# A change to a kernel

A Trainium2 kernel in raw Bass. Each change is traced through the code before it is run; then its result is given, and at the end why.

## The inputs

From the reference program:

~~~python
D_MODEL = 1024
BATCH = 1
SEQ = 128
DEPTH = 2
DEC_BATCH = 1
DEC_SEQ = 128
PAST_LEN = 128
GRID_W = 64
MIX_WIDTH = D_MODEL
HEAD_DIM = 64
ATT_WIDTH = MIX_WIDTH // 2
N_ATT_HEADS = ATT_WIDTH // HEAD_DIM
N_KV_HEADS = N_ATT_HEADS // 4
ML_WIDTH = MIX_WIDTH - ATT_WIDTH
N_ML_HEADS = 4
ML_HEAD_DIM = ML_WIDTH // N_ML_HEADS
MLSTM_CHUNK = 64
Q_BLOCK = 128
ROPE_BASE = 10000.0
N_EXPERTS = 16
N_EXPERT_GROUPS = 4
EXPERTS_PER_GROUP = N_EXPERTS // N_EXPERT_GROUPS
TOP_K = 2
D_EXPERT = 512
EPS = 1e-6
IN_WIDTHS = (ATT_WIDTH, N_KV_HEADS * HEAD_DIM, N_KV_HEADS * HEAD_DIM,
             ML_WIDTH, ML_WIDTH, ML_WIDTH, ML_WIDTH, 2 * N_ML_HEADS, 2 * N_ML_HEADS)
D_IN = sum(IN_WIDTHS)
kernel_name = 'hybrid_mlstm_gqa_grouped_moe_diffusion_step'
_drawn_inputs = setup_inputs
def setup_inputs(seed: int = 0) -> dict:
    key = jax.random.key(seed)
    ks = jax.random.split(key, 26)
    nrm = lambda k, shape, s=1.0: jax.random.normal(k, shape, jnp.float32) * s
    L = DEPTH
    return {
        'x_prompt': nrm(ks[0], (BATCH, SEQ, D_MODEL)),
        'x_sample': nrm(ks[1], (DEC_BATCH, DEC_SEQ, D_MODEL)),
        'c': nrm(ks[2], (DEC_BATCH, D_MODEL)),
        'cache_k': nrm(ks[3], (DEC_BATCH, L, PAST_LEN, N_KV_HEADS, HEAD_DIM)),
        'cache_v': nrm(ks[4], (DEC_BATCH, L, PAST_LEN, N_KV_HEADS, HEAD_DIM)),
        'state_C': nrm(ks[5], (DEC_BATCH, L, 2, N_ML_HEADS, ML_HEAD_DIM, ML_HEAD_DIM), 0.3),
        'state_n': nrm(ks[6], (DEC_BATCH, L, 2, N_ML_HEADS, ML_HEAD_DIM), 0.3),
        'state_m': nrm(ks[7], (DEC_BATCH, L, 2, N_ML_HEADS), 0.5),
        'c_ctx': nrm(ks[8], (D_MODEL,)),
        'w_mod': nrm(ks[9], (L, D_MODEL, 6 * D_MODEL), 0.5 * D_MODEL ** -0.5),
        'b_mod': nrm(ks[10], (L, 6 * D_MODEL), 0.02),
        'g_mix': 1.0 + nrm(ks[11], (L, D_MODEL), 0.1),
        'g_ffn': 1.0 + nrm(ks[12], (L, D_MODEL), 0.1),
        'w_in': nrm(ks[13], (L, D_MODEL, D_IN), D_MODEL ** -0.5),
        'b_igate': nrm(ks[14], (L, 2, N_ML_HEADS), 0.1),
        'b_fgate': jnp.linspace(3.0, 6.0, N_ML_HEADS, dtype=jnp.float32) + nrm(ks[15], (L, 2, N_ML_HEADS), 0.1),
        'g_q': 1.0 + nrm(ks[16], (L, HEAD_DIM), 0.1),
        'g_k': 1.0 + nrm(ks[17], (L, HEAD_DIM), 0.1),
        'g_mh': 1.0 + nrm(ks[18], (L, ML_WIDTH), 0.1),
        'w_out': nrm(ks[19], (L, MIX_WIDTH, D_MODEL), MIX_WIDTH ** -0.5),
        'w_router': nrm(ks[20], (D_MODEL, N_EXPERTS), D_MODEL ** -0.5),
        'b_router': nrm(ks[21], (N_EXPERTS,), 0.01),
        'w_e_gate': nrm(ks[22], (L, N_EXPERTS, D_MODEL, D_EXPERT), D_MODEL ** -0.5),
        'w_e_up': nrm(ks[23], (L, N_EXPERTS, D_MODEL, D_EXPERT), D_MODEL ** -0.5),
        'w_e_down': nrm(ks[24], (L, N_EXPERTS, D_EXPERT, D_MODEL), D_EXPERT ** -0.5),
    }
def setup_inputs(seed=0):
    import zlib
    import numpy as np
    out = dict(_drawn_inputs(seed))
    spreads = {}
    factors = {'g_q': 5.595, 'state_m': 2.681}
    for name, (base, spread) in spreads.items():
        noise = np.random.default_rng([zlib.crc32(name.encode()), seed]).standard_normal(out[name].shape)
        drawn = base * np.exp(spread * noise) if base else spread * noise
        out[name] = __import__('jax').numpy.asarray(drawn.astype(out[name].dtype))
    for name, factor in factors.items():
        out[name] = (out[name] * factor).astype(out[name].dtype)
    return out
~~~

## The kernel

This version passes the check below. Parts that the changes do not touch are left out, as marked.

~~~python
from collections import deque
from contextlib import ExitStack
import numpy as np
import concourse.bass as bass
from concourse import mybir
F32 = mybir.dt.float32
I32 = mybir.dt.int32
BF16 = mybir.dt.bfloat16
ALU = mybir.AluOpType
ACT = mybir.ActivationFunctionType
AX_X = mybir.AxisListType.X
P = 128
D = 1024
KD = D // P
DEPTH = 2
NB = 2
# ... lines 17 to 21 left out
MH = 4
MD = 128
# ... lines 24 to 52 left out
XR_STEPS, HA_STEPS, HV_STEPS, HP_STEPS = 6, 18, 8, 6
R_LOG, R_E, R_SEL, R_T, R_IN2, R_W, R_GS, R_MASK, R_G, R_POS, R_X = range(11)
def shape_constants():
# ... lines 56 to 66 left out
    out[:, C_IOTA:C_IOTA + P] = t[None, :] + 1
    out[:, C_TIE:C_TIE + 16] = np.where(np.arange(4)[None, :] < np.arange(4)[:, None], np.float32(0.0),
                                        np.finfo(np.float32).tiny).reshape(1, 16)
    for q in range(4):
        for e in range(NG):
            i, d, h = e // 8, e // 4 % 2, e % 4
            out[32 * q + e, C_SELG + 64 * i + 32 * d + h] = 1.0
            out[32 * q + e, C_SELR + e] = 1.0
    return out
SECTION_CHUNKS = {(l, s): (16 * s, 16) for l in range(DEPTH) for s in range(3)}
SECTION_CHUNKS[1, 2], SECTION_CHUNKS[1, 3] = (32, 8), (40, 8)
def section_slots(l, s):
# ... lines 79 to 91 stand in the diff
    plan = {}
    def put(key, bank, signalled=True):
        plan[key] = (bank, uses[bank], fulls[bank])
        uses[bank] += 1
        fulls[bank] += signalled
    for l in range(DEPTH):
        put(("rows", l), 6)
    for r in range(4):
        put(("x", r), r)
    put(("modrow", 0, 0), 7)
    put(("modcol", 0, 0), 7)
    for l in range(DEPTH):
        rot = [0]
        def turn(key):
            put((key, l), rot[0] % 4)
            rot[0] += 1
        put((("ssq1part", 0), l), 5 if l == 0 else 1)
        put((("ssq1", 0), l), 6 if l == 0 else 3)
        put((("ssq1part", 1), l), 4)
        put((("ssq1", 1), l), 5)
        put(("gates", l), 4)
# ... lines 113 to 121 stand in the diff
            put((("mrow", d, 0), l), 4 + 2 * d)
            put((("mrow", d, 1), l), 5 + 2 * d)
        for b in range(NB):
            turn(("mkT", b))
        for b in range(NB):
            turn(("ST", b))
        at = [0]
        def att(key):
            put((key, l), 4 + at[0] % 3)
            at[0] += 1
        for k in ("qT1", "kT1", "qT0", "kT0", "s10", "s11", "s12", "s13", "s00", "s01",
                  "p10", "p11", "p12", "p13", "p00", "p01", "o10", "o11", "o00", "o01", "oT1", "oT0"):
            att(k)
        for b in range(NB):
            for h in range(MH):
                if b == 1:
                    turn(("inter", h))
                turn(("num", b, h))
        for h in range(MH):
            turn(("C", h))
        turn("nT")
        for b in range(NB):
            turn(("mlT", b))
        for sec in later_sections(l):
            put(("modrow", *sec), 7)
            put(("modcol", *sec), 7)
        for i in range(4):
            turn(("mix", i))
        put(("shiftdot", l), 5)
        put(("ssq2", l), 6)
        for b in range(NB):
            put((("logits", b), l), 4 + b)
        for i in range(4):
            turn(("tok", i))
        put(("router", l), 6)
        put(("pos", l), 6)
        for i, bank in enumerate((0, 3, 1, 2)):
            put((("gather", 0, i), l), bank)
        for i in range(4):
# ... lines 161 to 175 left out
PROJ = {"mk": (1280, 512), "mq": (768, 512), "mv": (1792, 512), "aq": (0, 512), "akv": (512, 256),
        "mo": (2304, 512)}
def weight_plan():
    order = deque(range(RING))
    last, uses = {}, {}
    plan = {}
    def put(key):
        slot = order.popleft()
        plan[key] = (slot, uses.get(slot, 0), last.get(slot))
        uses[slot] = uses.get(slot, 0) + 1
        last[slot] = key
        order.append(slot)
    for i in range(section_slots(0, 0)):
        put(("mod", 0, 0, i))
    for l in range(DEPTH):
# ... lines 191 to 198 stand in the diff
            put(("out", l, i))
        for i in range(section_slots(*last_section(l))):
            put(("mod", *last_section(l), i))
        order = list(order)
        order = deque([*order[:l], *BESIDE, OVER, *order[l:]])
        for p in range(PAIRS):
            for i in range(6):
                put(("expert", l, p, i))
        order = deque(slot for slot in order if slot < RING)
    return plan
def build(nc, t):
    banks, weights = bank_plan(), weight_plan()
    with ExitStack() as ctx:
        def sem(name):
            return ctx.enter_context(nc.semaphore(name))
        def sb(name, shape, dt=F32, where=ctx):
            return where.enter_context(nc.sbuf_tensor(name, shape, dt))
# ... lines 216 to 222 left out
        cols = sb("cols", [P, DEPTH, ROWS_L])
        modc = sb("modc", [P, 2, MODC, NB])
        amp = sb("amp", [P, 2, 2, KD, NB])
        wg = sb("wg", [P, DEPTH * KD * NG + 16])
        wr = sb("wr", [P, KD, E])
        gbc = sb("gbc", [64, DEPTH, 2])
        gqk = sb("gqk", [P, DEPTH, 2, HD])
        brt = sb("brt", [P, E])
        m0 = sb("m0", [64, DEPTH, NB])
# ... lines 232 to 243 left out
        mnew = sb("mnew", [64, DEPTH])
        sdot = sb("sdot", [NB, E])
        zeros = sb("zeros", [P, 1], BF16)
        count_i = sb("count_i", [P, DEPTH], I32)
        hT = sb("hT", [P, KD, TOK])
        ident = cst[:, C_ID:C_ID + P]
        keep = cst[:, C_KEEP:C_KEEP + 2 * P].rearrange("p (d t) -> p d t", d=2)
        with ExitStack() as mixer:
            work = sb("work", [P, NB * MH * 2 * (MD + 1)], where=mixer)
            qk = sb("qk", [P, NB, QW], where=mixer)
            qkr = sb("qkr", [P, NB, QW], where=mixer)
            mk = sb("mk", [P, NB, ML], where=mixer)
# ... lines 256 to 264 stand in the diff
            pT1 = sb("pT1", [P, 4, 2, 2, P], where=mixer)
            W = sb("W", [P, 2, MH, NB, P], where=mixer)
            lone = sb("lone", [P, 64], where=mixer)
# ... lines 268 to 274 stand in the diff
        scans = prob[0:64, 8 * P:18 * P].rearrange("p (b q t) -> p b q t", b=NB, q=5)
        gl = prob[:, 18 * P:20 * P]
        on = qkr[:, :, 0:NQ * HD]
        inter_s = hT.ap().rearrange("p k t -> p (k t)")[:, MH * TOK:MH * TOK + 6 * (MD + 1)].rearrange("p (n d e) -> p n d e", n=3, d=2)
        with ExitStack() as experts:
            over = sb("over", [P, KD * WB], where=experts)
            lists = sb("lists", [P, KD, TOK], where=experts)
            xe = sb("xe", [P, KD, 4 * PLACES], where=experts)
            ex = sb("ex", [P, F], where=experts)
            hid = sb("hid", [P, KF, P], where=experts)
            ye = sb("ye", [P, NB, D], where=experts)
            rt = sb("rt", [P, 11, 32], where=experts)
            beside = sb("beside", [P, len(BESIDE), KD * WB], where=experts)
# ... lines 288 to 304 left out
        rowsin = prob[0:ROWS_L, 0:DEPTH * P].rearrange("p (l c) -> p l c", l=DEPTH)
# ... lines 306 to 316 left out
        names = ("ones_set cond_exp cond_silu mod_ready square_a square_v xr_ready h_a h_v h_p gate_plus awr_ready sdot_ready log1p scan_diff scan_exp "
# ... lines 318 to 320 left out
        (ones_set, cond_exp, cond_silu, mod_ready, square_a, square_v, xr_ready, h_a, h_v, h_p, gate_plus, awr_ready, sdot_ready, log1p, scan_diff, scan_exp,
# ... lines 322 to 324 left out
        (spill_turn, spill_landed, spill_pick, spill_gathered, spill_in, spill_hidden, spill_exp, spill_silu,
         spill_act, spill_turned, spill_cols, spill_down, spill_back) = (
            [sem(f"{n}{l}") for l in range(DEPTH)] for n in (
# ... lines 328 to 342 left out
        def mod_row(l, s):
            n = section_slots(l, s)
            return ring[:, weights["mod", l, s, n - 1][0], 0:n * P]
# ... lines 346 to 372 left out
        def squares_before(l, which):
            return 8 * l + 4 * which - (l > 0 and which == 1)
# ... lines 375 to 382 left out
        def _(sp):
# ... lines 384 to 394 left out
            def was_read(key):
                if key[0] == "mod":
# ... lines 397 to 401 left out
                    else:
                        full(sp, ("modcol", ml, ms))
# ... lines 404 to 409 left out
            def load_section(l, s, *which):
                first, chunks = SECTION_CHUNKS[l, s]
                n = section_slots(l, s)
                k = KD // n
                for i in which or range(n):
                    load(("mod", l, s, i), w_mod[l, :, k * i:k * (i + 1), first * P:(first + chunks) * P], k=k)
# ... lines 416 to 420 left out
                    taken(sp, ("x", 0), ("x", 1), ("x", 2), ("x", 3))
                dst = ring[:, slot, 0:KD * width].rearrange("p (k n) -> p k n", k=k)
                sp.dma_start(dst, src).then_inc(slot_landed[slot], 16)
            sp.dma_start(condr[:, 0, :], t["c_ctx"].rearrange("(p k) -> p k", k=KD)).then_inc(cond_in, 16)
            sp.dma_start(condr[:, 1, :], t["c"][0].rearrange("(p k) -> p k", k=KD)).then_inc(cond_in, 16)
            load_section(0, 0, 0)
            sp.dma_start(cst[:, 0:P], t["constants"][:, 0:P]).then_inc(const_in, 16)
            for b, name in enumerate(("x_prompt", "x_sample")):
                sp.dma_start(xtok[:, b, :], t[name][0]).then_inc(x_in, 16)
            load_section(0, 0, 1, 2, 3)
            for l in range(DEPTH):
# ... lines 432 to 439 stand in the diff
                load_section(*last_section(l))
                blocks = (w_gate, w_gate, w_up, w_up, w_down, w_down)
                for p in range(PAIRS):
                    parts = 2 if p == PAIRS - 1 else 1
                    for i, w in enumerate(blocks):
                        slot, _, last = weights["expert", l, p, i]
                        if last is not None:
                            was_read(last)
                        if last is None or last[1] < l:
                            if slot in BESIDE:
                                full(sp, ("o01", l))
# ... lines 451 to 484 left out
        def _(pe):
# ... lines 486 to 496 left out
            def section_rows(l, s, *which):
                n = section_slots(l, s)
                width, rows_in_slot = n * P, KD // n
                if 0 in which:
                    begin(("modrow", l, s))
                bank = ps[banks["modrow", l, s][0]]
                for i in which:
                    w = landed(("mod", l, s, i)).rearrange("p (k n) -> p k n", k=rows_in_slot)
# ... lines 505 to 511 left out
                    else:
                        done(("modrow", l, s), mm)
            def section_columns(l, s):
                taken(pe, ("modrow", l, s))
                bank = begin(("modcol", l, s))
                for j in range(section_slots(l, s)):
                    mm = pe.transpose(bank[:, j * P:(j + 1) * P], mod_row(l, s)[:, j * P:(j + 1) * P], ident)
                done(("modcol", l, s), mm)
# ... lines 520 to 565 left out
            pe.wait_ge(rows_in, 16 * ROW_LOADS * DEPTH)
            for l in range(DEPTH):
# ... lines 568 to 577 left out
            def section_sums(l, s):
                bank = begin(("modrow", l, s))
                pe.wait_ge(sum_step, SUM_STEPS * (l + 1))
                for b in range(NB):
                    for g in range(4):
                        mm = pe.matmul(bank[32 * g:32 * g + 32, :], lone[:, 31 - b:63 - b], modsum[b][:, g * 512:(g + 1) * 512],
                                       start=(b == 0), stop=(b == NB - 1))
                done(("modrow", l, s), mm)
            for l in range(DEPTH):
# ... lines 587 to 596 left out
                if l == 0:
# ... lines 598 to 600 left out
                    section_columns(0, 0)
# ... lines 602 to 606 left out
                def project(g, which=range(NB), fresh=False):
                    _, width = PROJ[g]
                    w = landed((g, l))[:, 0:KD * width].rearrange("p (k n) -> p k n", k=KD)
                    for b in which:
                        bank = begin(((g, b), l))
                        for k in range(KD):
                            if fresh:
                                ready, n = (h_v, HV_STEPS) if k % 2 else (h_a, HA_STEPS)
# ... lines 615 to 620 left out
                def project_turned(g, which):
                    w = landed((g, l)).rearrange("p (k n) -> p k n", k=KD)
                    for i in which:
# ... lines 624 to 630 left out
                def gates():
# ... lines 632 to 634 left out
                    pe.wait_ge(h_a, HA_STEPS * l + 8)
                    pe.wait_ge(h_v, HV_STEPS * l + 8)
# ... lines 637 to 659 left out
                            begin((("mrow", d, i), l))
                        for j in range(2):
                            for d in range(2):
                                key, r, q = (("mrow", d, i), l), 32 * d + 2 * i + j, slice(32 * d, 32 * d + 32)
                                mm = pe.matmul(ps[banks[key][0]][:, j * TOK:(j + 1) * TOK], ident[q, r:r + 1].broadcast_to([32, P]),
                                               scans[q, :, 0, :], start=True, stop=True)
                                if j == 1:
                                    done(key, mm)
                project("mk", fresh=True)
                project_turned("mq", (0,))
                gates()
                project_turned("mq", (1,))
# ... lines 672 to 683 stand in the diff
                    for h in range(MH):
                        mm = pe.transpose(bank[:, h * P:(h + 1) * P], mk[:, b, h * MD:(h + 1) * MD], ident)
                    done((("mkT", b), l), mm)
                def filling(*which):
                    for n in which:
                        at = (0, 2, 4, 5) if l == 0 else (0, 4)
                        if n in at:
                            section_rows(l, 2, at.index(n))
                filling(0)
                for b in range(NB):
                    bank = begin((("ST", b), l))
                    taken(pe, (("mkT", b), l), (("mq", 0), l), (("mq", 1), l))
                    for h in range(MH):
                        mm = pe.matmul(bank[:, h * P:(h + 1) * P], mkT[:, b, h, :], mqT[:, b, h, :],
                                       start=True, stop=True)
                    done((("ST", b), l), mm)
                filling(1, 2)
                pe.wait_ge(layer_in, 16 * LAYER_LOADS * (l + 1))
                for b in (1, 0):
                    bank = begin((f"qT{b}", l))
# ... lines 704 to 706 left out
                    done((f"qT{b}", l), mm)
# ... lines 708 to 735 left out
                        mm = pe.transpose(bank[:, j * P:(j + 1) * P], on[:, b, j * P:(j + 1) * P], ident)
                    done((f"oT{b}", l), mm)
                def cross_scores(i):
                    bank = begin((f"s1{i}", l))
                    par, g = i % 2, i // 2
                    for j in range(2):
                        mm = pe.matmul(bank[:, j * TOK:(j + 1) * TOK], qT[64 * par:64 * par + 64, 1, 2 * g + j, :],
                                       kT1[64 * par:64 * par + 64, g, :], start=True, stop=True)
                    done((f"s1{i}", l), mm)
                taken(pe, (("mv", 0), l), (("mv", 1), l), (("ST", 0), l))
                for h in range(MH):
                    own(0, h)
# ... lines 748 to 753 stand in the diff
                    carried(h)
                    own(1, h)
                cross_scores(3)
                taken(pe, ("qT0", l), ("kT0", l))
                for par in range(2):
                    bank = begin((f"s0{par}", l))
                    for j in range(4):
                        mm = pe.matmul(bank[:, j * P:(j + 1) * P], qT[64 * par:64 * par + 64, 0, j, :],
                                       kT0[64 * par:64 * par + 64, j // 2, :], start=True, stop=True)
                    done((f"s0{par}", l), mm)
                filling(4)
                for i in range(4):
# ... lines 766 to 782 left out
                taken(pe, (("akv", 0), l), (("akv", 1), l))
                for g in range(NKV):
                    bank = begin((f"o1{g}", l))
                    taken(pe, (f"p1{2 * g}", l), (f"p1{2 * g + 1}", l))
                    for n in range(4):
                        j, par = n // 2, n % 2
                        for kb in range(2):
                            v = cv[:, g, :] if kb == 0 else vx[:, 1, g, :]
                            mm = pe.matmul(bank[:, n * (HD + 1):(n + 1) * (HD + 1)], pT1[:, 2 * g + par, j, kb, :], v,
# ... lines 792 to 825 left out
                for i in range(4):
# ... lines 827 to 836 left out
                    if i == 0:
                        section_columns(l, 2)
# ... lines 839 to 855 left out
                def token_rows(i):
# ... lines 857 to 860 left out
                    if i != 2:
                        pe.wait_ge(h_a, HA_STEPS * l + 8 + (4, 8, None, 10)[i])
# ... lines 863 to 867 left out
                if l + 1 < DEPTH:
# ... lines 869 to 872 left out
                if l + 1 < DEPTH:
# ... lines 874 to 887 left out
                section_columns(*fill)
                warm((("scat", 0), l), 3)
                def gather(q, *which):
                    for i in which:
# ... lines 892 to 1050 left out
            for r in range(4):
                b, half = r % 2, r // 2
                taken(pe, (("y", 2 * b + half), DEPTH - 1))
# ... lines 1054 to 1058 left out
        def _(act):
            note, settle, step = stepper(act, act_step)
            act.preload_act_table_set("natural_log_exp_and_others")
            for l in range(DEPTH):
# ... lines 1063 to 1075 left out
            def section_row(l, s):
                key = ("modrow", l, s)
                bank = full(act, key)
                act.activation(mod_row(l, s), bank[:, 0:section_slots(l, s) * P], ACT.Copy).then_inc(free(key), 1)
# ... lines 1080 to 1103 left out
            def modulate(l, which, square, b, ks):
                for k in ks:
                    act.activation((h2 if which else hT)[:, k, b * P:(b + 1) * P], square[:, k, b * P:(b + 1) * P], ACT.Identity,
                                   scale=amp[:, l % 2, which, k, b:b + 1],
                                   bias=modc[:, l % 2, 3 * KD * which + k, b:b + 1]).then_inc(h_a, 1)
            for l in range(DEPTH):
# ... lines 1110 to 1123 left out
                if l == 0:
                    part_in(l, 1)
                    root_in(l, 1)
                    section_row(0, 0)
# ... lines 1128 to 1149 left out
                step(act.activation(rows[:, 2, :, :], rows[:, 1, :, :], ACT.Abs))
                step(act.activation(rows[:, 2, :, :], rows[:, 2, :, :], ACT.Exp, scale=-1.0))
                act.activation(rows[:, 2, :, :], rows[:, 2, :, :], ACT.Ln, bias=1.0).then_inc(log1p, 1)
                act.wait_ge(scan_diff, l + 1)
                for b in range(NB):
                    ins = act.activation(scans[:, b, 2:5, :], scans[:, b, 2:5, :], ACT.Exp)
                ins.then_inc(scan_exp, 1)
                for b in range(NB):
                    key = (("mv", b), l)
                    bank = full(act, key)
                    act.activation(mv[:, b, :, 0:MD], bank[:, :].rearrange("p (h e) -> p h e", h=MH), ACT.Copy).then_inc(free(key), 1)
                for b in range(NB):
# ... lines 1162 to 1168 stand in the diff
                decay(0)
                decay(1)
                act.wait_ge(qk_ssq, l + 1)
                power(qk_r[:, :, :], qk_r[:, :, :], HD).then_inc(qk_rstd, 1)
                for b in range(NB):
                    key = (("mo", b), l)
                    bank = full(act, key)
                    act.activation(og[:, b, :], bank[:, :], ACT.Exp, scale=-1.0).then_inc(free(key), 1)
                for b in range(NB):
                    key = (("mkT", b), l)
                    bank = full(act, key)
                    act.activation(mkT[:, b, :, :].rearrange("p h t -> p (h t)"), bank[:, :], ACT.Copy).then_inc(free(key), 1)
                for b in (1, 0):
                    key = (f"qT{b}", l)
                    bank = full(act, key)
                    act.activation(qT[:, b, :, :].rearrange("p h t -> p (h t)"), bank[:, :], ACT.Copy).then_inc(free(key), 1)
                def exponent(i):
                    key = (f"s1{i}", l) if i < 4 else (f"s0{i - 4}", l)
                    bank = full(act, key)
                    act.wait_ge(score_max, 6 * l + i + 1)
                    for j, n in enumerate(heads_of(i)):
                        width = 512 // len(heads_of(i))
                        c = j * width
                        ins = act.activation(prob[:, i * 512 + c:i * 512 + c + width], bank[:, c:c + width], ACT.Exp,
                                             bias=peaks[:, int(i < 4), n:n + 1])
                    ins.then_inc(free(key), 1)
# ... lines 1195 to 1200 stand in the diff
                    act.activation(num[:, 0, h, :, :].rearrange("p d e -> p (d e)"), bank[:, 0:2 * (MD + 1)],
                                   ACT.Copy).then_inc(free(key), 1)
                def carry(h):
                    key = (("inter", h), l)
                    bank = full(act, key)
                    if h == 3:
                        taken(act, (("num", 1, 0), l))
                    for d in range(2):
                        ins = act.activation(inter_s[:, h % 3, d, :], bank[:, d * (MD + 1):(d + 1) * (MD + 1)], ACT.Copy,
                                             scale=qc[:, 1, 1, d * MH + h:d * MH + h + 1])
                    ins.then_inc(free(key), 1)
                for i in range(3):
# ... lines 1213 to 1217 left out
                spread(("p10", l), pT1[:, 0, :, :, :].rearrange("p j k t -> p (j k t)"))
                spread(("p12", l), pT1[:, 2, :, :, :].rearrange("p j k t -> p (j k t)"))
# ... lines 1220 to 1245 left out
                section_row(l, 2)
# ... lines 1247 to 1260 left out
                section_row(*last_section(l))
# ... lines 1262 to 1266 left out
                def pick_out(q, *which):
                    for i in which:
# ... lines 1269 to 1308 left out
        def _(dve):
# ... lines 1310 to 1316 left out
            dve.memset(wg[:, DEPTH * KD * NG:], 0.0).then_inc(ones_set, 1)
# ... lines 1318 to 1323 left out
            for l in range(DEPTH):
                bank = full(dve, ("rows", l))
                dve.tensor_copy(cols[:, l, :], bank[:, 0:ROWS_L]).then_inc(free(("rows", l)), 1)
            taken(dve, ("rows", DEPTH - 1))
            def modulation_columns(l, s):
                key = ("modcol", l, s)
                bank = full(dve, key)
                first, chunks = SECTION_CHUNKS[l, s]
                span, n = slice(first, first + chunks), section_slots(l, s)
                dve.tensor_tensor(modc[:, l % 2, span, :].rearrange("p (g j) b -> p g j b", g=4),
                                  bank[:, 0:n * P].rearrange("p (j g r) -> p g j r", j=n, g=4)[:, :, :, 0:NB],
                                  per_col(cols[:, l, span].rearrange("p (g j) -> p g j", g=4), NB),
                                  ALU.add).then_inc(free(key), 1)
                taken(dve, key)
                if s in (0, 2):
                    which, scale, g = (0, KD, A_GMIX) if s == 0 else (1, 4 * KD, A_GFFN)
                    dve.scalar_tensor_tensor(amp[:, l % 2, which, :, :], modc[:, l % 2, scale:scale + KD, :], 1.0,
                                             per_col(cols[:, l, g:g + KD], NB), ALU.add, ALU.mult).then_inc(mod_ready, 1)
# ... lines 1342 to 1344 left out
            def modulate(l, square, b, ks):
                for k in ks:
                    dve.tensor_scalar(hT[:, k, b * P:(b + 1) * P], square[:, k, b * P:(b + 1) * P],
                                      amp[:, l % 2, 0, k, b:b + 1], modc[:, l % 2, k, b:b + 1],
                                      ALU.mult, ALU.add).then_inc(h_v, 1)
            def normalise(l):
# ... lines 1351 to 1358 left out
                if l == 0:
                    modulation_columns(0, 0)
# ... lines 1361 to 1367 left out
            def residual(l, name, gate, which=range(4)):
                for i in which:
# ... lines 1370 to 1376 left out
                                                           x, ALU.mult, ALU.add)
                    ins.then_inc(free(key), 1)
            def add_experts(l):
                for i in range(4) if l + 1 < DEPTH else (0, 2, 1, 3):
                    key = (("y", i), l)
                    bank = full(dve, key)
                    for j in range(4):
                        dj, c = 4 * (i % 2) + j, i // 2
                        x = xT[:, dj, c * P:(c + 1) * P]
                        ins = dve.scalar_tensor_tensor(x, bank[:, j * P:(j + 1) * P], modc[:, l % 2, 5 * KD + dj, c:c + 1], x,
                                                       ALU.mult, ALU.add)
                    ins.then_inc(free(key), 1)
# ... lines 1389 to 1395 stand in the diff
                        w = slot_space(slot).rearrange("p (k n) -> p k n", k=2)
                        for k in (2 * i, 2 * i + 1):
                            for b in range(NB):
                                if k > 0:
                                    dve.wait_ge(sum_step, SUM_STEPS * l + NB * k + b - 1)
                                one = cT[:, NB * k + b:NB * k + b + 1]
                                if k == 0:
                                    ins = dve.tensor_scalar(modsum[b], w[:, k % 2, :], one, None, ALU.mult)
# ... lines 1404 to 1414 stand in the diff
                    step(dve.tensor_scalar(gqk[:, :, 0, :], gqk[:, :, 0, :], HD ** -0.5, None, ALU.mult))
                dve.wait_ge(log1p, l + 1)
                step(dve.scalar_tensor_tensor(rows[:, 1, :, :], rows[:, 1, :, :], 0.0, rows[:, 2, :, :], ALU.min, ALU.subtract))
                for b in range(NB):
                    for d in range(2):
                        q, way = slice(32 * d, 32 * d + 32), slice(None, None, 1 - 2 * d)
                        note(dve.tensor_tensor_scan(rows[q, 3, b, way], ones[q, :], rows[q, 1, b, way], 0.0,
                                                         ALU.mult, ALU.add))
                settle()
                step(dve.tensor_tensor(scans[:, :, 1, :], rows[:, 0, :, :], rows[:, 3, :, :], ALU.subtract))
                for b in range(NB):
                    for d in range(2):
# ... lines 1427 to 1432 left out
                    note(dve.scalar_tensor_tensor(scans[:, b, 3, :], rows[:, 3, b, :], -1.0, scans[:, b, 0, :],
                                                       ALU.mult, ALU.subtract))
                    for d in range(2):
                        q, last = slice(32 * d, 32 * d + 32), (P - 1) * (1 - d)
                        dve.tensor_scalar(scans[q, b, 4, :], scans[q, b, 1, :], scans[q, b, 0, last:last + 1], None, ALU.subtract)
                settle()
                for d in range(2):
                    q, last = slice(32 * d, 32 * d + 32), (P - 1) * (1 - d)
                    ins = dve.tensor_scalar(mnew[q, l:l + 1], scans[q, 0, 3, last:last + 1], -1.0, None, ALU.mult)
                ins.then_inc(scan_diff, 1)
                for i in range(2):
                    key = (("mq", i), l)
# ... lines 1445 to 1451 stand in the diff
                                bank[:, :].rearrange("p (n d c) -> p n d c", n=8, d=2)[:, :, :, 0:MH]).then_inc(free(key), 1)
                taken(dve, key)
                def gaps(d):
                    for i in range(2):
                        key = (("mrow", d, i), l)
                        bank = full(dve, key)
                        for j in range(2):
                            for b in range(NB):
                                h, c = 2 * i + j, j * TOK + b * P
                                ins = dve.tensor_scalar(W[:, d, h, b, :], bank[:, c:c + P], qc[:, b, 0, d * MH + h:d * MH + h + 1],
# ... lines 1462 to 1467 stand in the diff
                    dve.tensor_copy(qk[:, b, NQ * HD:], bank[:, 0:NKV * HD])
# ... lines 1469 to 1475 stand in the diff
                ins.then_inc(qk_ssq, 1)
                dve.wait_ge(qk_rstd, l + 1)
                for b in range(NB):
                    heads = qkr[:, b, :].rearrange("p (h d) -> p h d", d=HD)
                    note(dve.tensor_tensor(heads, qk[:, b, :].rearrange("p (h d) -> p h d", d=HD),
                                           per_col(qk_r[:, b, :], HD), ALU.mult))
                settle()
                for b in range(NB):
                    heads = qkr[:, b, :].rearrange("p (h d) -> p h d", d=HD)
                    dve.tensor_tensor(heads[:, 0:NQ, :], heads[:, 0:NQ, :], repeat(gqk[:, l, 0, :], NQ), ALU.mult)
                    ins = dve.tensor_tensor(heads[:, NQ:, :], heads[:, NQ:, :], repeat(gqk[:, l, 1, :], NKV), ALU.mult)
# ... lines 1487 to 1490 left out
                turned = work[:, 0:QW].rearrange("p (h d) -> p h d", d=HD)
                direct = work[:, QW:2 * QW].rearrange("p (h d) -> p h d", d=HD)
                dve.tensor_tensor(direct, heads, repeat(cst[:, C_COS:C_COS + HD], NQ + NKV), ALU.mult)
                pieces = [a.rearrange("p h (r s i) -> p h r s i", r=2, s=2) for a in (turned, heads)]
                sin = cst[:, C_SIN:C_SIN + HD].rearrange("p (r s i) -> p r s i", r=2, s=2)
                for r in range(2):
                    for half in range(2):
                        ins = dve.tensor_tensor(pieces[0][:, :, r, half, :], pieces[1][:, :, r, 1 - half, :],
                                                repeat(sin[:, r, half, :], NQ + NKV), ALU.mult)
                step(ins)
                dve.tensor_tensor(heads, direct, turned, ALU.add).then_inc(qk_ready, 1)
                def open_gate(b, lo, hi):
                    dve.wait_ge(gate_plus, NB * l + b + 1)
                    note(dve.reciprocal(og[:, b, lo:hi], og[:, b, lo:hi]))
                open_gate(0, 0, ML)
                dve.wait_ge(decay_ready, 2 * (l + 1))
                for b in range(NB):
                    key = (("ST", b), l)
                    bank = full(dve, key)
                    for d in range(2):
                        ins = dve.tensor_tensor(W[:, d, :, b, :], bank[:, :].rearrange("p (h t) -> p h t", h=MH),
                                                W[:, d, :, b, :], ALU.mult)
                    ins.then_inc(free(key), 1)
                def divisors(b):
                    den = num[:, b, :, :, MD]
                    step(dve.scalar_tensor_tensor(dn[:, b, :, :], den, -1.0, den, ALU.mult, ALU.max))
                    step(dve.tensor_tensor(dn[:, b, :, :], dn[:, b, :, :], qc[:, b, 2, :].rearrange("p (d h) -> p h d", d=2), ALU.max))
                    step(dve.reciprocal(dn[:, b, :, :], dn[:, b, :, :]))
# ... lines 1519 to 1528 left out
                def score_peaks(*which):
                    for i in which:
# ... lines 1531 to 1538 left out
                    dve.tensor_copy(dst, bank[:, 0:dst.shape[1]]).then_inc(free(key), 1)
                def attended(b):
                    for g in range(NKV):
                        key = (f"o{b}{g}", l)
                        o = full(dve, key)[:, 0:4 * (HD + 1)].rearrange("p (n d) -> p n d", n=4)
                        share = shares[:, b, 4 * g:4 * g + 4]
                        step(dve.reciprocal(share, o[:, :, HD]))
                        dve.tensor_tensor(on[:, b, 4 * g * HD:4 * (g + 1) * HD].rearrange("p (n d) -> p n d", n=4), o[:, :, 0:HD],
                                          per_col(share, HD), ALU.mult).then_inc(free(key), 1)
                dve.wait_ge(layer_in, 16 * LAYER_LOADS * (l + 1))
                dve.tensor_copy(C0[:, :, MD:MD + 1], cols[:, l, A_N0:ROWS_L].unsqueeze(2)).then_inc(c0_ready, 1)
                spread(("kT1", l), kT1[:, :, :].rearrange("p g t -> p (g t)"))
# ... lines 1551 to 1556 stand in the diff
                joined(1)
                taken(dve, (("num", 0, MH - 1), l))
                divisors(0)
                spread(("p11", l), pT1[:, 1, :, :, :].rearrange("p j k t -> p (j k t)"))
                spread(("p13", l), pT1[:, 3, :, :, :].rearrange("p j k t -> p (j k t)"))
                spread(("p01", l), pT0[:, 1, :, :].rearrange("p j t -> p (j t)"))
                heads_out(0).then_inc(head_sum, 1)
                joined(2)
                joined(3)
                taken(dve, (("num", 1, MH - 1), l))
                divisors(1)
                heads_out(1).then_inc(head_sum, 1)
# ... lines 1569 to 1587 left out
                modulation_columns(l, 2)
# ... lines 1589 to 1663 left out
                modulation_columns(*last_section(l))
# ... lines 1665 to 1733 left out
        def _(pool):
# ... lines 1735 to 1746 left out
            for l in range(DEPTH):
# ... lines 1748 to 1762 left out
            for l in range(DEPTH):
                if l == 0:
                    pool.wait_ge(gate_in, 16 * GATE_LOADS)
                for b in range(NB):
                    taken(pool, (("aq", b), l), (("akv", b), l))
# ... lines 1768 to 1783 left out
                if l + 1 < DEPTH:
# ... lines 1785 to 1811 left out
            pool.wait_ge(kv_out, 32 * DEPTH)
# ... lines 1813 to 1815 left out
_OUTS = [("y_prompt", (1, P, D)), ("y_sample", (1, P, D)), ("new_cache_k", (1, DEPTH, P, NKV, HD)),
         ("new_cache_v", (1, DEPTH, P, NKV, HD)), ("new_state_C", (1, DEPTH, 2, MH, MD, MD)),
         ("new_state_n", (1, DEPTH, 2, MH, MD)), ("new_state_m", (1, DEPTH, 2, MH))]
# ... lines 1819 to 1832 left out
~~~

## The check

Each version is built for the chip and then run in the instruction-level simulator with its race detector on. The run must end, and the outputs must be finite and agree with the reference within bounds. A version can fail by a data race, a semaphore race, a deadlock, NaN or inf, wrong values, a read of memory that it has not written, or a refusal by the build. The simulator fills memory that was never written with NaN and refuses most reads of bytes that still belong to an earlier tile. The race detector takes semaphore waits and drains, with what follows from them, as order. Queue order serves between TensorE's matmuls and transposes, except in the row-tile case below; on another engine it does not order a compute instruction's write after an earlier compute instruction's read, whatever the distance. It also counts as data races, when nothing orders them, two engines on one PSUM bank and 32-partition quadrant, reads included; two matmuls from different row tiles of one tiling mode into one bank and quadrant; and two Pool instructions in which different Q7 cores both read or both write the same 16 partitions, the cores being counted from each operand's start partition. A wait on an engine's compute instruction covers its earlier compute instructions. Most reads of SBUF or PSUM bytes last written under another tensor's name are refused, padding included.

## Change 1, to the kernel above

~~~diff
--- before.py
+++ after.py
@@ -79,13 +79,12 @@
     return SECTION_CHUNKS[l, s][1] // 4
 def section_reads(l, s, i):
     return sum(section_slots(*sec) - 1 for sec in SECTION_CHUNKS if sec < (l, s) and sec[1] != 1) + i
-def sums_section(l):
-    return (l, 1)
 def last_section(l):
     return later_sections(l)[-1]
 def later_sections(l):
-    return [(l, 2), (l + 1, 0) if l + 1 < DEPTH else (l, 3)]
+    return [(l, 1), (l, 2), (l + 1, 0) if l + 1 < DEPTH else (l, 3)]
 BETWEEN = {"mk": (0,), "mq": (1, 2), "mv": (3,)}
+SUM_TURNS = (((0, 1, 2), (3,), ()), ((0, 1, 2), (3,), ()))
 def bank_plan():
     uses = [0] * 8
     fulls = [0] * 8
@@ -113,9 +112,6 @@
         for g in PROJ:
             for b in range(NB):
                 turn((g, b))
-            if g in ("aq", "akv"):
-                put(("modrow" if g == "aq" else "modcol", *sums_section(l)), rot[0] % 4)
-                rot[0] += 1
         put(("gateT", l), 5)
         put(("scanT", l), 6)
         for d in range(2):
@@ -191,8 +187,8 @@
         for g in PROJ:
             put((g, l))
             for i in BETWEEN.get(g, ()):
-                put(("mod", *sums_section(l), i))
-        for sec in later_sections(l)[:-1]:
+                put(("mod", l, 1, i))
+        for sec in later_sections(l)[1:-1]:
             for i in range(section_slots(*sec)):
                 put(("mod", *sec, i))
         for i in range(2):
@@ -256,9 +252,8 @@
             kw = sb("kw", [P, 2, MH, MD], where=mixer)
             mv = sb("mv", [P, NB, MH, MD + 1], where=mixer)
             og = sb("og", [P, NB, ML], where=mixer)
-            mkT = sb("mkT", [P, NB, MH, P], where=mixer)
+            sideways = sb("sideways", [P, 2, NB, MH, P], where=mixer)
             mqT = sb("mqT", [P, NB, MH, P], where=mixer)
-            qT = sb("qT", [P, NB, 4, P], where=mixer)
             kT0 = sb("kT0", [P, NKV, P], where=mixer)
             kT1 = sb("kT1", [P, NKV, 2 * P], where=mixer)
             prob = sb("prob", [P, 12 * 256], where=mixer)
@@ -268,7 +263,8 @@
         sq = work[:, 0:KD * TOK].rearrange("p (k t) -> p k t", k=KD)
         num = work[:, :].rearrange("p (b h d e) -> p b h d e", b=NB, h=MH, d=2)
         cat = hT
-        modsum = (pT1[:, :, :, :, :].rearrange("p i j k t -> p (i j k t)"), work[:, 0:16 * P])
+        mkT, qT = sideways[:, 0], sideways[:, 1]
+        modsum = (pT1[:, :, :, :, :].rearrange("p i j k t -> p (i j k t)"), sideways[:, :, :, :, :].rearrange("p i b h t -> p (i b h t)"))
         Cn = qk[:, :, :].rearrange("p b n -> p (b n)")[:, 0:8 * (MD + 1)].rearrange("p (g e) -> p g e", g=8)
         pT0 = mkT[:, :, :, :]
         rows = prob[0:64, 0:8 * P].rearrange("p (i b t) -> p i b t", i=4, b=NB)
@@ -432,8 +428,8 @@
                 for g, (c0, width) in PROJ.items():
                     load((g, l), w_in[l, :, :, c0:c0 + width], width)
                     if g in BETWEEN:
-                        load_section(*sums_section(l), *BETWEEN[g])
-                for sec in later_sections(l)[:-1]:
+                        load_section(l, 1, *BETWEEN[g])
+                for sec in later_sections(l)[1:-1]:
                     load_section(*sec)
                 for i in range(2):
                     load(("out", l, i), w_out[l, :, :, i * WB:(i + 1) * WB])
@@ -672,12 +668,11 @@
                 gate_rows()
                 project("mv")
                 project("aq")
-                section_sums(*sums_section(l))
                 scan_columns()
                 max_rows()
                 project("akv")
-                section_columns(*sums_section(l))
                 project("mo")
+                section_sums(l, 1)
                 for b in range(NB):
                     bank = begin((("mkT", b), l))
                     taken(pe, (("mk", b), l))
@@ -748,6 +743,7 @@
                 taken(pe, ("qT1", l), ("kT1", l))
                 for i in range(3):
                     cross_scores(i)
+                section_columns(l, 1)
                 taken(pe, (("ST", 1), l))
                 pe.wait_ge(c0_ready, l + 1)
                 for h in range(2):
@@ -1162,7 +1158,6 @@
                     key = (("aq", b), l)
                     bank = full(act, key)
                     act.activation(qk[:, b, 0:NQ * HD], bank[:, :], ACT.Copy).then_inc(free(key), 1)
-                section_row(*sums_section(l))
                 def decay(d):
                     taken(act, (("mrow", d, 0), l), (("mrow", d, 1), l))
                     act.activation(W[:, d, :, :, :], W[:, d, :, :, :], ACT.Exp, scale=-1.0).then_inc(decay_exp, 1)
@@ -1195,6 +1190,7 @@
                 def spread(key, dst):
                     bank = full(act, key)
                     act.activation(dst, bank[:, :], ACT.Copy).then_inc(free(key), 1)
+                section_row(l, 1)
                 for h in range(MH):
                     key = (("num", 0, h), l)
                     bank = full(act, key)
@@ -1389,7 +1385,7 @@
             for l in range(DEPTH):
                 normalise(l)
                 dve.memset(mv[:, :, :, MD:MD + 1], 1.0)
-                def section_sums(l, s, *which):
+                def section_sums(l, s, which):
                     for i in which:
                         slot, n, _ = weights["mod", l, s, i]
                         dve.wait_ge(slot_landed[slot], 16 * (n + 1))
@@ -1404,11 +1400,9 @@
                                 else:
                                     ins = dve.scalar_tensor_tensor(modsum[b], w[:, k % 2, :], one, modsum[b], ALU.mult, ALU.add)
                                 ins.then_inc(sum_step, 1)
-                dve.wait_ge(h_a, HA_STEPS * l + 8)
-                dve.wait_ge(h_v, HV_STEPS * l + 8)
                 step(dve.memset(lone[:, :], 0.0))
                 step(dve.memset(lone[:, 31:32], 1.0))
-                section_sums(*sums_section(l), 0, 1, 2)
+                section_sums(l, 1, SUM_TURNS[l][0])
                 if l == 0:
                     dve.wait_ge(gate_in, 16 * GATE_LOADS)
                     dve.wait_ge(small_in, 16 * SMALL_LOADS)
@@ -1445,7 +1439,7 @@
                     bank = full(dve, key)
                     dve.tensor_copy(mqT[:, :, 2 * i:2 * i + 2, :].rearrange("p b h t -> p h b t"),
                                     bank[:, :].rearrange("p (h b t) -> p h b t", h=2, b=NB)).then_inc(free(key), 1)
-                section_sums(*sums_section(l), 3)
+                section_sums(l, 1, SUM_TURNS[l][1])
                 key = ("scanT", l)
                 bank = full(dve, key)
                 dve.tensor_copy(qc[:, :, :, :].rearrange("p b q (d h) -> p (b q) d h", d=2),
@@ -1462,6 +1456,7 @@
                                                         0.0, ALU.subtract, ALU.max)
                         ins.then_inc(free(key), 1)
                 gaps(0)
+                section_sums(l, 1, SUM_TURNS[l][2])
                 for b in range(NB):
                     key = (("akv", b), l)
                     bank = full(dve, key)
@@ -1469,7 +1464,6 @@
                     dve.tensor_copy(vx[:, b, :, 0:HD], bank[:, NKV * HD:2 * NKV * HD].rearrange("p (g d) -> p g d", g=NKV))\
                         .then_inc(free(key), 1)
                 gaps(1)
-                modulation_columns(*sums_section(l))
                 for b in range(NB):
                     dve.wait_ge(qk_sq, NB * l + b + 1)
                     ins = dve.tensor_reduce(qk_r[:, b, :], qkr[:, b, :].rearrange("p (h d) -> p h d", d=HD), AX_X, ALU.add)
@@ -1551,6 +1545,7 @@
                 spread(("kT0", l), kT0[:, :, :].rearrange("p g t -> p (g t)"))
                 open_gate(1, 0, ML // 2)
                 score_peaks(0, 1, 2)
+                modulation_columns(l, 1)
                 open_gate(1, ML // 2, ML)
                 score_peaks(3, 4, 5)
                 joined(0)
~~~

### Trace

1. The diff, in order.
- `sums_section` goes. `later_sections(l)` becomes `[(l,1),(l,2),...]`. `SUM_TURNS` is new.
- `bank_plan`: modrow and modcol of (l,1) leave the rotation over banks 0-3. Through the loop over `later_sections` they land on bank 7.
- `weight_plan` and SP loads: `later_sections(l)[1:-1]`, with section (l,1) still loaded through `BETWEEN`.
- SBUF: `mkT` and `qT` become the two halves of `sideways`, and `mqT` moves behind them. `modsum[1]` moves from `work` to `sideways`.
- PE: `section_sums(l, 1)` goes after `project("mo")`, and `section_columns(l, 1)` after three `cross_scores`.
- ACT: `section_row(l, 1)` moves to before the `num` copies.
- DVE: two waits on `h_a` and `h_v` go, the sums take tuples, and `modulation_columns(l, 1)` follows `score_peaks(0, 1, 2)`.

2. Load order. In the old code `later_sections(l)[:-1]` was `[(l,2)]`, and the new `[1:-1]` of three entries is again `[(l,2)]`. `last_section` is unchanged. The sequence of `put` and `load` calls for weights is therefore identical: mk, m1_0, mq, m1_1, m1_2, mv, m1_3, aq, akv, mo, four of (0,2), out, and so on. This closes.

3. Shapes. `sideways` holds 2·2·4·128 = 2048 columns per partition. `modsum[b][:, g*512:(g+1)*512]` reaches 2048, which fits. `sideways[:, 0]` is `[P, NB, MH, P]`, as `mkT` was. `sideways[:, 1]` is `[P, 2, 4, P]`, as `qT` was. The total space does not grow.

4. Does ACT write `mkT` while PE still reads `modsum[1]`? The write waits for `full(act, (("mkT", b), l))`. That comes from transposes issued on PE after `section_sums(l, 1)`, and the Trainium skill's tensor engine page says matmuls start and complete in program order. The `qT` copy waits for a still later PE group. Both are ordered.

5. Are the removed `h_a` and `h_v` waits missed? They kept DVE from overwriting `work`, where `sq` lives, while `modulate` on ACT (`h_a`) and on DVE (`h_v`) reads it. The sums now write `pT1` and `sideways` instead. Later DVE writes into `work` (`turned`, `direct`) come after `full` of mq, whose PE projections read the whole of hT and so follow the modulation. This closes. At l = 1, `sideways` shares space with expert buffers, but DVE has already waited for `full` of every `("y", i)`, after PE's reads of them.

6. Sum counts. `SUM_TURNS[l]` gives (0,1,2), then (3,), then (). Each i covers two k and two b, hence 4 increments and 16 per layer in the same order, with the k > 0 wait on the step before. The empty third turn adds nothing, and the three calls pass tuples to `which`. No fault here.

7. Rotation of banks 0-3. With the two entries gone, twelve projections put mkT at 0 and 1, ST at 2 and 3, num(0,h) at 0..3, inter0 at 0 and num(1,0) at 1. mkT0 now waits on akv0, which DVE frees after `gaps(0)`. `gaps(0)` needs mrow, issued on PE before `project("akv")`. No cycle there.

8. Bank 7, which now holds the moved pair. Is the plan's order the order in which PE opens the bank? The plan runs, for l = 0:
`put(("modrow", 0, 0), 7)`, `put(("modcol", 0, 0), 7)`, use counts 0 and 1;
then for sec (0,1): modrow count 2, modcol count 3;
then for sec (0,2): modrow count 4, modcol count 5;
then (1,0): 6 and 7.
So modrow(0,2) may open only once four users of bank 7 have been freed, modcol(0,1) the fourth among them.

9. PE's order for l = 0 after `project("mo")`:
 a. `section_sums(0, 1)`: `begin(("modrow", 0, 1))` needs 2 frees, from modrow(0,0) and modcol(0,0). Both came in `normalise`. It runs.
 b. mkT for b = 0, 1.
 c. `filling(0)`.
 d. ST, `filling(1, 2)`, the qT transposes, own(0,h), three cross scores.
 e. `section_columns(0, 1)`.

10. What does `filling(0)` do? `at = (0, 2, 4, 5)` for l = 0, and n = 0 is in it with `at.index(0)` = 0, so it calls `section_rows(0, 2, 0)`. There `if 0 in which: begin(("modrow", l, s))` opens modrow(0,2) on bank 7. By step 8 that asks for 4 frees. The third comes from ACT's `section_row(0, 1)`. The fourth is `modulation_columns(0, 1)` on DVE, whose `then_inc(free(key), 1)` sits on an add behind `full(dve, ("modcol", 0, 1))`. That full is signalled by `done(("modcol", l, s), mm)` in `section_columns(0, 1)`, item e, which lies behind `filling(0)` in PE's own queue.

11. Can anything else supply the fourth free? The other increments of bank 7's free semaphore belong to later sections, which PE opens later still. The body of `begin` is left out. The plan entry carries `uses[bank]`, and a `begin` that did not wait for the previous user would let PE write into a bank not yet evacuated. In the old code modcol(l,1) had a rotating bank, so modrow(l,2) was preceded on bank 7 only by modcol(l,0), long since freed. The change of bank together with the late `section_columns` makes the cycle: PE waits for DVE, and DVE waits for an instruction behind PE's wait.

12. Do other engines merely stall? ACT can pass the mkT copies and then waits for qT, which PE never issues. DVE gets as far as `full` of ST. SP stalls behind slots. Nothing breaks the cycle, and l = 1 has the same shape with `at = (0, 4)`.

13. A second place: the reuse of the slot of ("mod", 0, 1, 3), which holds `mod_row(0, 1)`, now waits for a later modcol. The value of `RING` is left out, so this stays open, and PE stops before it anyway.

14. Weighing. Layout, counts and the orders on `sideways` hold. The bank 7 order fails on every schedule: `begin(("modrow", 0, 2))` in `filling(0)` waits for modcol(0,1), which the same queue issues later. No earlier race was found. The forecast is a hang in layer 0, just after the mkT transposes.

Verdict before the run: it deadlocks (chance of passing: 4 in 100).

### Result

The version deadlocked.

~~~text
DeadlockException: Deadlock detected!
simulate(): machine quiescent with 24 timeline(s) still parked — deadlock:
  core 0 I-4017: parked on SemWait { wait: SyncWait { sync_type: semaphore, id: 104, ant_name: Some("bank_full4"), wait_mode: sem_ge_imm, wait_value: Some(4), wait_reg: None }, receive_overhead_ns: 8 }
  core 0 I-4760: parked on SemWait { wait: SyncWait { sync_type: semaphore, id: 102, ant_name: Some("bank_full2"), wait_mode: sem_ge_imm, wait_value: Some(5), wait_reg: None }, receive_overhead_ns: 7 }
[cut]
~~~

## Trying a fix

Step 10 found it. `bank_full4` >= 4 is ACT's wait for `qT1`; `bank_full2` >= 5 is DVE's for `("ST", 0)`. Both are PE groups behind `filling(0)`; the message is cut before any PE line. All fillings that precede `section_columns(l, 1)` must follow it.

~~~diff
--- before.py
+++ after.py
@@ -685,5 +685,4 @@
                         if n in at:
                             section_rows(l, 2, at.index(n))
-                filling(0)
                 for b in range(NB):
                     bank = begin((("ST", b), l))
@@ -693,5 +692,4 @@
                                        start=True, stop=True)
                     done((("ST", b), l), mm)
-                filling(1, 2)
                 pe.wait_ge(layer_in, 16 * LAYER_LOADS * (l + 1))
                 for b in (1, 0):
@@ -758,5 +756,5 @@
                                        kT0[64 * par:64 * par + 64, j // 2, :], start=True, stop=True)
                     done((f"s0{par}", l), mm)
-                filling(4)
+                filling(0, 1, 2, 4)
                 for i in range(4):
                     bank = begin((f"p1{i}", l))
~~~

PE now opens bank 7 in plan order. `modulation_columns(l, 1)` needs only the first three cross scores, `section_row(l, 1)` and `section_columns(l, 1)`, all reachable before the joined filling. Section order and read counts stay. The later reads hold ring slots longer, but no printed PE step in between needs a later load. A race on `sideways` or the unprinted ring size remains the risk; success is likelier than not. Chance of passing: 77 in 100.

The patched version failed with a data race.

~~~text
RaceCondition: Single-core race (core 0)
WRITE(beside) without proper synchronization with prior op READ(mqT) which is Activation instruction #97, but this WRITE is only synchronized with Activation instructions through #90. The current op is SDMA packets on HWDGE queue of SP (qSPDynamicHW) engines 0,1,2,3,4,5,6,7,8,9,10,11,12,13,14,15 (#29 on engine 0).
Prior Instruction I-4085 : ACT Activation out=[dt.float32@work_set+1548:[[2064, 128], [1, 128]], dt.float32@hr_set+6:[[8, 128], [1, 1]]] in=[dt.float32@mqT_set+768:[[1024, 128], [1, 128]], 0, 1, 0] func=ActivationFunctionType.Square  update:S[act_step]++1
[cut]
~~~

### A second try, on top of the first

The first fault is gone: SP's load into `beside` runs, waiting on `full(sp, ("o01", l))`, a group behind the moved fillings. A race that the hang hid now shows. The write is synchronised with ACT through #90 only; #97, a `Square` reading 128 columns from `mqT` at 768, is later. So the likely left-out head code still uses `mqT` after the attention that `o01` closes. The change set this off: replacing `mkT`, `mqT`, `qT` of 1024 columns each by `sideways` of 2048 and then `mqT` moves `mqT` up by 1024, to where `qT` lay, under `beside`. Bytes under `beside` must be finished by `o01`. Putting `mqT` first restores that: `sideways[:, 1]` lies exactly at the old `qT`. A later wait in SP would cure it too, but would delay the load.

~~~diff
--- before.py
+++ after.py
@@ -253,6 +253,6 @@
             mv = sb("mv", [P, NB, MH, MD + 1], where=mixer)
             og = sb("og", [P, NB, ML], where=mixer)
+            mqT = sb("mqT", [P, NB, MH, P], where=mixer)
             sideways = sb("sideways", [P, 2, NB, MH, P], where=mixer)
-            mqT = sb("mqT", [P, NB, MH, P], where=mixer)
             kT0 = sb("kT0", [P, NKV, P], where=mixer)
             kT1 = sb("kT1", [P, NKV, 2 * P], where=mixer)
~~~

`mqT` takes the old place of `mkT`, `mkT` that of `mqT`, and `qT` is back in its own, so `beside` again covers only bytes that PE has read before `o01`. The space total is unchanged. New is that `modsum[1]` reaches under `beside`: at l = 1 DVE writes there after `full` of every `("y", i)`, behind PE's expert reads. A later fault behind the race, in left-out lines, is the remaining risk. Chance of passing: 80 in 100.

The patched version passed the check.

The runs confirm both cures: the first ended the hang, the second the race. The patched version was not run on a chip. It keeps the change; the early fillings between PE's stages are given up. Three phrases overreach. "must follow it": moving the pair's work ahead of `filling(0)` could also serve. "needs only": `layer_in` and `gate_plus` also precede `modulation_columns(l, 1)`. "covers only bytes": `beside`'s extent is unprinted. The head code was a guess.

## Why change 1 failed

Bank users are counted in plan order, so PE has to begin them in that order. The body of `begin` is left out; its wait for that count is read from the plan entry. Before the change the pair's turns in banks 0-3 kept it out of the count that `filling(0)` waits for. A chip would hang too, since the waits are unsatisfiable (not run).

The second rule: `mixer` and `experts` tensors share bytes by their order of allocation, and the printed wait that covers those bytes for a load into `beside` is the one for `o01`. Bytes beneath it need their last access ordered before that load, here by that group. Before the change `mqT` was allocated 1024 columns lower, and the ScalarE read of it did not meet that load.

The trace in hindsight. Steps 8 to 11 decided the hang by bank 7's plan order against PE's order, but they miscounted. `put(((("mrow", d, 1), l), 5 + 2 * d)` is the line they missed, written in the code as `put((("mrow", d, 1), l), 5 + 2 * d)`: at d = 1 it puts a user on bank 7 between modcol(0,0) and modrow(0,1). Step 8's counts 2 to 7 are therefore 3 to 8, and modrow(0,2) waits for five frees, that of modcol(0,1) being the fifth. Step 9a needs three frees, not two: that of modrow(0,0) comes from ACT's `section_row(0, 0)`, that of modcol(0,0) from DVE's `modulation_columns(0, 0)` in `normalise`, and that of the mrow user from DVE's `gaps(1)`. It still runs. Step 11 is false where it gives all other increments on bank 7 to later sections, and where it says that only modcol(l,0) preceded modrow(l,2) there in the old code: the mrow user did too. The cycle stands. Step 12's stopping points, ACT at qT and DVE at ST, match the two printed waits. Step 10's numbers shift by one as well: its third free, that of modrow(0,1), is the fourth. It is blocked too, as step 12's order implies, so only three of five arrive.

The trace missed the second fault. Step 1 saw `mqT` move and step 3 checked only sizes and the total; nobody asked what lay over its new place, so step 14's "Layout, counts and the orders on `sideways` hold" is too wide: the layout does not. Step 5 leaned on partly unprinted code of `normalise`. Step 13's doubt did not bite in the patched version, which leaves `section_columns(l, 1)` where the change put it and passes; there the fillings no longer precede it.

To carry over. When a change moves a PSUM user to another bank in a use-count plan, list that bank's users in plan order beside the order in which PE begins them, and check that every free a `begin` waits for comes from work not queued behind it. When it reorders SBUF allocations, check also what shares the bytes of each tensor that moved.
